# PEER expert loop: contiguous high, paired and low gate layout for the second product, with a matching fold of the half chunk

A Trainium2 kernel in raw Bass, reviewed for correctness before it was run.

## The reference

~~~python
import math
import jax
import jax.numpy as jnp
from jax import lax
import numpy as np
D_MODEL = 1024
BATCH = 1
SEQ = 512
DEPTH = 1
ATTN_HEADS = 8
HEAD_DIM = 64
ATTN_WIDTH = ATTN_HEADS * HEAD_DIM
MOBA_BLOCK = 256
MOBA_TOPK = 3
MOBA_QCHUNK = 128
REL_BUCKETS = 32
REL_MAX_DISTANCE = 2048
GMLP_WIDTH = D_MODEL // 2
GMLP_GROUPS = 8
GMLP_GROUP_DIM = GMLP_WIDTH // GMLP_GROUPS
GMLP_CHUNK = 128
PEER_HEADS = 8
PEER_NKEYS = 128
PEER_EXPERTS = PEER_NKEYS * PEER_NKEYS
PEER_QDIM = 128
PEER_HALF = PEER_QDIM // 2
PEER_TOPK = 16
PEER_TOKCHUNK = 128
IN_WIDTH = 3 * ATTN_WIDTH + 2 * GMLP_WIDTH + 2 * D_MODEL
NORM_EPS = 1e-6
NEG_INF = -1e30
kernel_name = "hybrid_moba_gmlp_peer_block"
def rms_norm(x, g):
    xf = x.astype(jnp.float32)
    y = xf * lax.rsqrt(jnp.mean(xf * xf, axis=-1, keepdims=True) + NORM_EPS)
    return (y * g.astype(jnp.float32)).astype(x.dtype)
def layer_norm(x, g, b):
    xf = x.astype(jnp.float32)
    mu = jnp.mean(xf, axis=-1, keepdims=True)
    xc = xf - mu
    var = jnp.mean(xc * xc, axis=-1, keepdims=True)
    y = xc * lax.rsqrt(var + NORM_EPS) * g.astype(jnp.float32) + b.astype(jnp.float32)
    return y.astype(x.dtype)
def t5_bucket(rel):
    max_exact = REL_BUCKETS // 2
    n = jnp.maximum(rel, 0)
    nf = jnp.maximum(n, max_exact).astype(jnp.float32)
    large = max_exact + (jnp.log(nf / max_exact) / math.log(REL_MAX_DISTANCE / max_exact)
                         * (REL_BUCKETS - max_exact)).astype(jnp.int32)
    large = jnp.minimum(large, REL_BUCKETS - 1)
    return jnp.where(n < max_exact, n, large)
def moba_attention(q, k, v, rel_bias):
    B, S, H, dh = q.shape
    nb = -(-S // MOBA_BLOCK)
    pad = nb * MOBA_BLOCK - S
    q = q.transpose(0, 2, 1, 3)
    k = jnp.pad(k.transpose(0, 2, 1, 3), ((0, 0), (0, 0), (0, pad), (0, 0)))
    v = jnp.pad(v.transpose(0, 2, 1, 3), ((0, 0), (0, 0), (0, pad), (0, 0)))
    kb = k.reshape(B, H, nb, MOBA_BLOCK, dh)
    vb = v.reshape(B, H, nb, MOBA_BLOCK, dh)
    scale = dh ** -0.5
    q_blk = jnp.arange(S) // MOBA_BLOCK
    n_slots = min(MOBA_TOPK, nb - 1)
    if n_slots > 0:
        k_mean = jnp.mean(kb.astype(jnp.float32), axis=3)
        score = jnp.einsum('bhsd,bhnd->bhsn', q.astype(jnp.float32), k_mean)
        fully_past = jnp.arange(nb)[None, :] < q_blk[:, None]
        score = jnp.where(fully_past, score, NEG_INF)
        _, sel = lax.top_k(score, n_slots)
    else:
        sel = jnp.zeros((B, H, S, 0), jnp.int32)
    sel_valid = jnp.arange(n_slots)[None, :] < q_blk[:, None]
    nc = S // MOBA_QCHUNK
    q_c = q.reshape(B, H, nc, MOBA_QCHUNK, dh).transpose(2, 0, 1, 3, 4)
    sel_c = sel.reshape(B, H, nc, MOBA_QCHUNK, n_slots).transpose(2, 0, 1, 3, 4)
    valid_c = sel_valid.reshape(nc, MOBA_QCHUNK, n_slots)
    rb = rel_bias.T.astype(jnp.float32)
    b_ix = jnp.arange(B)[:, None, None]
    h_ix = jnp.arange(H)[None, :, None]
    offs = jnp.arange(MOBA_BLOCK)
    def one_chunk(args):
        qc, selc, validc, ci = args
        q_pos = ci * MOBA_QCHUNK + jnp.arange(MOBA_QCHUNK)
        own = (ci * MOBA_QCHUNK) // MOBA_BLOCK
        k_own = lax.dynamic_index_in_dim(kb, own, axis=2, keepdims=False)
        v_own = lax.dynamic_index_in_dim(vb, own, axis=2, keepdims=False)
        rel = q_pos[:, None] - (own * MOBA_BLOCK + offs)[None, :]
        lg = (jnp.einsum('bhqd,bhkd->bhqk', qc, k_own).astype(jnp.float32) * scale
              + rb[:, t5_bucket(rel)])
        logits = [jnp.where(rel >= 0, lg, NEG_INF)]
        for j in range(n_slots):
            idx = selc[..., j]
            k_j = kb[b_ix, h_ix, idx]
            rel_j = q_pos[:, None] - (idx[..., None] * MOBA_BLOCK + offs)
            lg = (jnp.einsum('bhqd,bhqkd->bhqk', qc, k_j).astype(jnp.float32) * scale
                  + rb[h_ix[..., None], t5_bucket(rel_j)])
            logits.append(jnp.where(validc[:, j][:, None], lg, NEG_INF))
        p = jax.nn.softmax(jnp.concatenate(logits, axis=-1), axis=-1).astype(vb.dtype)
        out = jnp.einsum('bhqk,bhkd->bhqd', p[..., :MOBA_BLOCK], v_own)
        for j in range(n_slots):
            v_j = vb[b_ix, h_ix, selc[..., j]]
            out = out + jnp.einsum('bhqk,bhqkd->bhqd',
                                   p[..., (j + 1) * MOBA_BLOCK:(j + 2) * MOBA_BLOCK], v_j)
        return out
    out = lax.map(one_chunk, (q_c, sel_c, valid_c, jnp.arange(nc)))
    return out.transpose(1, 0, 3, 2, 4).reshape(B, S, H * dh)
def spatial_gating(z_u, z_v, ln_g, ln_b, w_s, b_s):
    B, S, _ = z_u.shape
    u = jax.nn.gelu(z_u)
    v = layer_norm(jax.nn.gelu(z_v), ln_g, ln_b)
    nch = S // GMLP_CHUNK
    vc = v.reshape(B, nch, GMLP_CHUNK, GMLP_GROUPS, GMLP_GROUP_DIM)
    causal = jnp.tril(jnp.ones((GMLP_CHUNK, GMLP_CHUNK), dtype=bool))
    w = jnp.where(causal, w_s, jnp.zeros((), w_s.dtype)).astype(v.dtype)
    mixed = jnp.einsum('gts,bnsgc->bntgc', w, vc) + b_s.T[:, :, None].astype(v.dtype)
    return u * mixed.reshape(B, S, GMLP_WIDTH)
def token_mixing(h, w_in, gmlp_ln_g, gmlp_ln_b, gmlp_w_s, gmlp_b_s, rel_bias,
                 w_branch_attn, w_branch_gmlp, w_out):
    B, S, _ = h.shape
    proj = h @ w_in
    a3 = 3 * ATTN_WIDTH
    cuts = [ATTN_WIDTH, 2 * ATTN_WIDTH, a3, a3 + GMLP_WIDTH, a3 + 2 * GMLP_WIDTH,
            a3 + 2 * GMLP_WIDTH + D_MODEL]
    q, k, v, z_u, z_v, g_attn, g_gmlp = jnp.split(proj, cuts, axis=-1)
    heads = (B, S, ATTN_HEADS, HEAD_DIM)
    y_attn = moba_attention(q.reshape(heads), k.reshape(heads), v.reshape(heads), rel_bias)
    y_gmlp = spatial_gating(z_u, z_v, gmlp_ln_g, gmlp_ln_b, gmlp_w_s, gmlp_b_s)
    merged = (jax.nn.sigmoid(g_attn) * (y_attn @ w_branch_attn)
              + jax.nn.sigmoid(g_gmlp) * (y_gmlp @ w_branch_gmlp))
    return merged @ w_out
def peer_ffn(h, w_query, sub_keys, expert_u, expert_v):
    B, S, D = h.shape
    T = B * S
    x = h.reshape(T, D)
    q = (x @ w_query).reshape(T, PEER_HEADS, 2, PEER_HALF).astype(jnp.float32)
    sk = sub_keys.astype(jnp.float32)
    s1 = jnp.einsum('thd,kd->thk', q[:, :, 0], sk[0])
    s2 = jnp.einsum('thd,kd->thk', q[:, :, 1], sk[1])
    v1, i1 = lax.top_k(s1, PEER_TOPK)
    v2, i2 = lax.top_k(s2, PEER_TOPK)
    cand = (v1[..., :, None] + v2[..., None, :]).reshape(T, PEER_HEADS, PEER_TOPK * PEER_TOPK)
    sc, flat = lax.top_k(cand, PEER_TOPK)
    e = (jnp.take_along_axis(i1, flat // PEER_TOPK, axis=-1) * PEER_NKEYS
         + jnp.take_along_axis(i2, flat % PEER_TOPK, axis=-1))
    g = jax.nn.softmax(sc, axis=-1).astype(h.dtype)
    nchunk = T // PEER_TOKCHUNK
    def one_chunk(args):
        xc, ec, gc = args
        u = expert_u[ec]
        a = jax.nn.gelu(jnp.einsum('cd,chkd->chk', xc, u))
        return jnp.einsum('chk,chkd->cd', gc * a, expert_v[ec])
    out = lax.map(one_chunk, (x.reshape(nchunk, PEER_TOKCHUNK, D),
                              e.reshape(nchunk, PEER_TOKCHUNK, PEER_HEADS, PEER_TOPK),
                              g.reshape(nchunk, PEER_TOKCHUNK, PEER_HEADS, PEER_TOPK)))
    return out.reshape(B, S, D)
def setup_inputs(seed: int = 0) -> dict:
    key = jax.random.key(seed)
    ks = jax.random.split(key, 24)
    f32 = jnp.float32
    L = DEPTH
    def nrm(k, shape, scale):
        return jax.random.normal(k, shape, f32) * scale
    return {
        "x": nrm(ks[0], (BATCH, SEQ, D_MODEL), 1.0),
        "c": nrm(ks[1], (BATCH, D_MODEL), 1.0),
        "ada_w": nrm(ks[2], (L, D_MODEL, 6 * D_MODEL), 0.5 * D_MODEL ** -0.5),
        "ada_b": nrm(ks[3], (L, 6 * D_MODEL), 0.02),
        "pre_g1": 1.0 + nrm(ks[4], (L, D_MODEL), 0.02),
        "post_g1": 1.0 + nrm(ks[5], (L, D_MODEL), 0.02),
        "w_in": nrm(ks[6], (L, D_MODEL, IN_WIDTH), D_MODEL ** -0.5),
        "gmlp_ln_g": 1.0 + nrm(ks[7], (L, GMLP_WIDTH), 0.02),
        "gmlp_ln_b": nrm(ks[8], (L, GMLP_WIDTH), 0.02),
        "gmlp_w_s": nrm(ks[9], (L, GMLP_GROUPS, GMLP_CHUNK, GMLP_CHUNK), GMLP_CHUNK ** -0.5),
        "gmlp_b_s": 1.0 + nrm(ks[10], (L, GMLP_GROUPS, GMLP_CHUNK), 0.02),
        "rel_bias": nrm(ks[11], (REL_BUCKETS, ATTN_HEADS), 0.5),
        "w_branch_attn": nrm(ks[12], (L, ATTN_WIDTH, D_MODEL), ATTN_WIDTH ** -0.5),
        "w_branch_gmlp": nrm(ks[13], (L, GMLP_WIDTH, D_MODEL), GMLP_WIDTH ** -0.5),
        "w_out": nrm(ks[14], (L, D_MODEL, D_MODEL), D_MODEL ** -0.5),
        "pre_g2": 1.0 + nrm(ks[15], (L, D_MODEL), 0.02),
        "post_g2": 1.0 + nrm(ks[16], (L, D_MODEL), 0.02),
        "peer_w_query": nrm(ks[17], (L, D_MODEL, PEER_HEADS * PEER_QDIM), D_MODEL ** -0.5),
        "peer_sub_keys": nrm(ks[18], (L, 2, PEER_NKEYS, PEER_HALF), PEER_HALF ** -0.5),
        "peer_u": nrm(ks[19], (L, PEER_EXPERTS, D_MODEL), D_MODEL ** -0.5),
        "peer_v": nrm(ks[20], (L, PEER_EXPERTS, D_MODEL), D_MODEL ** -0.5),
    }
def reference(x, c, ada_w, ada_b, pre_g1, post_g1, w_in, gmlp_ln_g, gmlp_ln_b,
              gmlp_w_s, gmlp_b_s, rel_bias, w_branch_attn, w_branch_gmlp, w_out,
              pre_g2, post_g2, peer_w_query, peer_sub_keys, peer_u, peer_v):
    cond = jax.nn.silu(c)
    for l in range(DEPTH):
        mod = cond @ ada_w[l] + ada_b[l]
        sh1, sc1, gt1, sh2, sc2, gt2 = jnp.split(mod[:, None, :], 6, axis=-1)
        h = rms_norm(x, pre_g1[l]) * (1.0 + sc1) + sh1
        y = token_mixing(h, w_in[l], gmlp_ln_g[l], gmlp_ln_b[l], gmlp_w_s[l], gmlp_b_s[l],
                         rel_bias, w_branch_attn[l], w_branch_gmlp[l], w_out[l])
        x = x + gt1 * rms_norm(y, post_g1[l])
        h = rms_norm(x, pre_g2[l]) * (1.0 + sc2) + sh2
        y = peer_ffn(h, peer_w_query[l], peer_sub_keys[l], peer_u[l], peer_v[l])
        x = x + gt2 * rms_norm(y, post_g2[l])
    return x
_drawn_inputs = setup_inputs
def setup_inputs(seed=0):
    import zlib
    import numpy as np
    out = dict(_drawn_inputs(seed))
    spreads = {}
    factors = {'gmlp_ln_g': 3.466, 'gmlp_ln_b': 3.648, 'gmlp_b_s': 2.87, 'post_g2': 8.0}
    for name, (base, spread) in spreads.items():
        noise = np.random.default_rng([zlib.crc32(name.encode()), seed]).standard_normal(out[name].shape)
        drawn = base * np.exp(spread * noise) if base else spread * noise
        out[name] = jnp.asarray(drawn.astype(out[name].dtype))
    for name, factor in factors.items():
        out[name] = (out[name] * factor).astype(out[name].dtype)
    return out
~~~

## The kernel before

This version passed the check below.

Parts that the change does not touch are left out, as marked.

~~~python
from contextlib import ExitStack
import math
import numpy as np
import concourse.bass as bass
from concourse import mybir
P = 128
D = 1024
S = 512
NT = S // P
KD = D // P
HALF = 512
H, DH = 8, 64
AW = H * DH
GW = D // 2
G, GD = 8, 64
BUCKETS, MAX_DIST = 32, 2048
PH, NK, QD = 8, 128, 128
TOPK = 16
EPS = 1e-6
NEG = -1e30
LOWEST = -3.0e38
F32 = mybir.dt.float32
F32R = mybir.dt.float32r
U32 = mybir.dt.uint32
ALU = mybir.AluOpType
ACT = mybir.ActivationFunctionType
AX = mybir.AxisListType.X
N_ADA, N_IN = 6 * D // HALF, (3 * AW + 2 * GW + 2 * D) // HALF
ADA_COLS = 4
ADA_ORDER = [0, 2, 1, 3] + list(range(ADA_COLS, N_ADA))
IN_ORDER = [0, 1, 4, 2, 3] + list(range(5, N_IN))
BLOCKS = [("in", b) for b in IN_ORDER] + [(kind, b) for kind in ("branch", "out") for b in range(2)]
SLOT = {block: (n + 1) % 2 for n, block in enumerate(BLOCKS[:N_IN])}
SLOT |= {("branch", 0): 0, ("branch", 1): 1, ("out", 0): 2, ("out", 1): 0}
TURN = {block: sum(SLOT[other] == SLOT[block] for other in BLOCKS[:n]) for n, block in enumerate(BLOCKS)}
RING = 3
PAIRS = [(block, q) for two in (range(2), range(2, 4)) for block in BLOCKS[:2] for q in two] \
    + [(block, q) for block in BLOCKS[2:N_IN + 2] for q in range(4)]
PAIR_NO = {pair: p for p, pair in enumerate(PAIRS)}
THIRD_HI = 18
# ... lines 41 to 53 left out
GRP, XGRP = 4, 2
EXTRA = (1, 3)
PART = 3
ROWS = GRP + XGRP
DT = NT - 1
EX = P // 2
DS = DT * P - EX
STEP = 4
N_STEP = NK // STEP
RUN, AHEAD_AT = 16, 9
N_RUN = NK // RUN
BEGUN = 2
BEGUN_WITH = {61 + 2 * n: (n // 4, n % 4) for n in range(8)}
# ... lines 67 to 81 left out
PIECES = ((0, 3, TOPK), (3, 8, 4), (8, TOPK, 1))
FROM = [sum((i1 - i0) * nj for i0, i1, nj in PIECES[:n]) for n in range(4)]
CANDS = FROM[3]
PAST = FROM[1] // 4 - 3
EARLY = 24
PICKS_WITH = EARLY - 4
OWN, SPLIT = NT - 1, NT - 2
POOL_ROWS = (0, 2, 0, 1)
# ... lines 90 to 104 left out
LATE_COLS = [("col", 1), ("col", 3)]
# ... lines 106 to 114 left out
LOW, HIGH = (0, 1, 2, 3), (4, 5, 6, 7)
# ... lines 116 to 147 left out
BESIDE = [("sc", 2, q) for q in range(4)] + [("pq", 3, f) for f in range(2)] \
    + [("sc", 3, q) for q in range(4)] + [("kT", t) for t in range(1, DT)]
place(BESIDE, range(4))
AHEAD = [(k, part) for k in range(N_RUN) for part in range(4)]
AHEAD_WITH = {}
for _g in range(4, EARLY):
    AHEAD_WITH[_g] = [AHEAD.pop(0) for _ in range(min(len(AHEAD), 1 if _g < 10 else 2))]
AHEAD_OUT = {_g + 1: k for _g in AHEAD_WITH for k, part in AHEAD_WITH[_g] if part == 3}
WITH_GROUP = [("match", 2, 0)] + [("query", 3, n) for n in range(PH)] + [("match", 3, 0)]
NORMS = [(0, t) for t in range(NT)] + [(k, t) for t in range(NT) for k in (1, 2)]
NORM_NO = {norm: n + 1 for n, norm in enumerate(NORMS)}
def build(nc, x, c, ada_w, ada_b, rows_g, w_in, ln_gb, w_s, b_s, rel, w_branch, w_out, w_query, keys,
  u_exp, u_by_key, v_exp, hot, ident_in, anti_in, out):
    bias_dram = nc.dram_tensor("bias_scratch", [H, 2 * S], F32, kind="Internal").ap()
    ctx = ExitStack()
    with ctx:
        def sb(name, shape, dt=F32):
            return ctx.enter_context(nc.sbuf_tensor(name, shape, dt))
        def sem(name):
            return ctx.enter_context(nc.semaphore(name))
# ... lines 168 to 205 left out
        gains = at("gains", 0, [P, 3, D])
        ada_blk = at("ada_blk", 175.5, [P, 2, KD, HALF])
        gg = at("gg", 191.5, [P, NT, D])
        h2_own = at("h2_own", 20, [P, D])
# ... lines 210 to 214 left out
        h2T = at("h2T", 119.5, [P, KD, S])
        wq = at("wq", 135.5, [P, 2, KD, HALF])
        cands = at("cands", 167.5, [P, PH, CANDS])
        top = at("top", 171, [P, 2 * PH, TOPK])
# ... lines 219 to 241 left out
        split_at = 183.5
        h2_hi = at("h2_hi", split_at, [P, KD, DS], F32R)
        h2_lo = at("h2_lo", split_at + 10, [P, KD, DS], F32R)
        picksT = at("picksT", 178.5, [P, 3, DS])
        h2x = at("h2x", 203.5, [P, D])
        idx_by = at("idx_by", 182.25, [P, NK // GRP, ROWS], U32)
        ex_picks = at("ex_picks", 183, [P, 2, EX])
        gate_by = at("gate_by", 175.5, [P, NK // GRP, ROWS])
        first_hot1 = [at(f"first_hot1_{r}", kb, [P, 4, P]) for r, kb in enumerate((109.5, 111.5))]
# ... lines 251 to 255 left out
        lane_i = at("lane_i", 174.5, [P, P], mybir.dt.int32)
        lane = at("lane", 175, [P, P])
        staged = [at("staged0", 35.5, [P, NK, P]), at("staged1", 99.5, [P, NK, P]), at("staged2", 67.5, [P, NK, EX])]
        u_raw = at("u_raw", 35.5, [P, STEP, KD, P])
        v_raw = at("v_raw", 51.5, [P, STEP, D])
        w_row = at("w_row", 131.5, [P, STEP, DS])
        u_hi = at("u_hi", 137.5, [P, 2, KD, P], F32R)
        u_lo = at("u_lo", 145.5, [P, 2, KD, P], F32R)
        v_hi = at("v_hi", 153.5, [P, 2, D], F32R)
        v_lo = at("v_lo", 161.5, [P, 2, D], F32R)
        gel = at("gel", 169.5, [P, 2, DS])
        gated = at("gated", 172.5, [P, 2, DS])
        g_both = at("g_both", 177, [P, 2, DS, 2], F32R)
        u_rows = [at(f"u_rows{s}", 99.5 + 4 * s, [P, D]) for s in range(ROWS)]
        v_rows = [at(f"v_rows{s}", kb, [P, D]) for s, kb in enumerate((0, 4, 8, 12, 123.5, 127.5))]
        x_back = at("x_back", 35.5, [P, NT, D])
        u_early = [at(f"u_early{s}", 4 * s, [P, KD, P]) for s in range(4)]
        a_out = [at(f"a_out{s}", 28 + 1.25 * s, [P, DS]) for s in range(3)]
        a_early = at("a_early", 32.5, [P, DS])
        h2T_kept = at("h2T_kept", 0, [P, KD, DS])
        gel_begun = [at(f"gel_begun{c}", 12 + 1.25 * c, [P, DS]) for c in range(BEGUN)]
        acc_x = at("acc_x", 24, [P, D])
        fold = at("fold", 32, [P, 2, EX])
        y_out = at("y_out", 99.5, [P, DT, D])
        y_parts = at("y_parts", 111.5, [P, D])
        junk3 = at("junk3", 115.5, [P, D])
        tiny = small[:, 224:256]
        idx_u, idx_v = tiny[:, 0:ROWS].bitcast(U32), tiny[:, ROWS:2 * ROWS].bitcast(U32)
        dots, dots_gelu, coef = (tiny[:, n * ROWS:(n + 1) * ROWS] for n in (2, 3, 4))
        y_sq, y_rstd = tiny[:, 0:7], tiny[:, 7:11]
        def y_bank(t, f):
            return (banks[2 * t + f] if t < DT - 1 else banks[6 + f])[:, :]
        def mod(row):
            return gate2[:, :] if row == 5 else mods3[:, row - 2, :]
        def cols(a, n=1):
            return small[:, a:a + n]
        sumsq, ms, rstd = (lambda k, t: cols(4 * k + t)), (lambda k, t: cols(16 + 4 * k + t)), \
            (lambda k, t: cols(32 + 4 * k + t))
        mhalf = cols(48)
        one = cols(49)
        four_picks = small[:, 216:224].rearrange("p (a j) -> p a j", a=2)
        bs = cols(52, G)
        bn, mv = (lambda t: cols(60 + 6 * t, 6)), (lambda t: cols(84 + 2 * t, 2))
# ... lines 299 to 308 left out
        banks = [ctx.enter_context(nc.psum_tensor(f"bank{i}", [P, HALF], F32)) for i in range(8)]
        bank_full = [sem(f"bank_full{i}") for i in range(8)]
        bank_free = [sem(f"bank_free{i}") for i in range(8)]
        def bank(*job):
            return banks[PLACES[job][0]]
        def take(eng, *job):
            eng.wait_ge(bank_full[PLACES[job][0]], PLACES[job][1] + 1)
# ... lines 316 to 351 left out
        picked, merge_read, own_gelu_done = (
            sem(n) for n in ("picked", "merge_read", "own_gelu_done"))
        w_stored = [sem(f"w_stored{i}") for i in range(2)]
        w_upper_stored = sem("w_upper_stored")
        x_saved, x_returned = sem("x_saved"), sem("x_returned")
        u_raw_in, v_raw_in, w_row_in = ([sem(f"{n}{q}") for q in range(STEP)]
                                        for n in ("u_raw_in", "v_raw_in", "w_row_in"))
        u_hi_done, u_lo_done, v_hi_done, v_lo_done, a_full, gel_done, gated_done, g_hi_done, g_lo_done, v_done = (
            sem(n) for n in ("u_hi_done", "u_lo_done", "v_hi_done", "v_lo_done", "a_full", "gel_done",
                             "gated_done", "g_hi_done", "g_lo_done", "v_done"))
        y_full, y_squared, y_normed = sem("y_full"), sem("y_squared"), sem("y_normed")
        h2x_in, ex_ready, ex_in, ex_placed = (sem(n) for n in ("h2x_in", "ex_ready", "ex_in", "ex_placed"))
        fold_ready, parts_copied, folded = sem("fold_ready"), sem("parts_copied"), sem("folded")
        idx_u_set, idx_v_set, u_rows_in, v_rows_in, u_rows_used, v_rows_used = (
            [sem(f"{n}{part}") for part in range(ROWS // PART)]
            for n in ("idx_u_set", "idx_v_set", "u_rows_in", "v_rows_in", "u_rows_used", "v_rows_used"))
        coef_tick, acc_tick = sem("coef_tick"), sem("acc_tick")
        a_early_full, a_copied, a_saved, a_early_in = (
            sem(n) for n in ("a_early_full", "a_copied", "a_saved", "a_early_in"))
        chunks_summed, mods_ready = sem("chunks_summed"), sem("mods_ready")
        out_ready, out_stored = sem("out_ready"), sem("out_stored")
        dve_tick, pool_passed, scores_read = sem("dve_tick"), sem("pool_passed"), sem("scores_read")
        w_dram = nc.dram_tensor("w_scratch", [P, SPLIT, NK, P], F32, kind="Internal").ap()
        x_dram = nc.dram_tensor("x_scratch", [S, D], F32, kind="Internal").ap()
        DS_GROUPS = P // 4
        ALL_GROUPS = DS // 4
        v_rows_by = v_exp.rearrange("(i b) d -> b i d", b=NK)
        class Blocks:
            def __init__(self, array, axis):
                self.array, self.axis = array, axis
            def __getitem__(self, b):
                at_b = slice(b, b + 1) if isinstance(b, int) else bass.ds(b, 1)
                if self.axis == 0:
                    return self.array[at_b].rearrange("o p n -> (o p) n")
# ... lines 386 to 388 left out
        a_dram = nc.dram_tensor("a_scratch", [N_RUN, P, DS], F32, kind="Internal").ap()
# ... lines 390 to 392 left out
        def pair_done(eng, p):
# ... lines 394 to 396 left out
            else:
                eng.wait_ge(pairs_used, sum(not jobs_of(r)[2] for r in range(p + 1)))
        def landed(eng, block, halves=(0, 1)):
            for half in halves:
# ... lines 401 to 411 left out
        def w_src(kind, b):
            return sources[kind][:, b * HALF:(b + 1) * HALF].rearrange("(k p) n -> p k n", p=P)
        block = ctx.enter_context(nc.Block())
        @block.sync
        def _(sp):
            sp.dma_start(ccol, c).then_inc(c_in, 16)
            sp.dma_start(ident[:, :], ident_in).then_inc(ident_landed, 16)
            sp.dma_start(col_src[0:16, :], ada_b[0:2 * D].rearrange("(r p) -> r p", p=P)).then_inc(col_in, 16)
            sp.dma_start(col_src[16:24, :], rows_g[0:D].rearrange("(r p) -> r p", p=P)).then_inc(col_in, 16)
# ... lines 421 to 487 left out
            def load_gates(q, b):
                sp.dma_start(w_row[:, q, 0:DS - EX].rearrange("p (t n) -> p t n", t=SPLIT), w_rows[b]).then_inc(w_row_in[q], 16)
            def store_gates(t):
                sp.wait_ge(w_staged, DS_GROUPS * (t + 1))
# ... lines 492 to 504 left out
            sp.wait_ge(a_early_full, N_RUN)
            sp.dma_start(h2T_kept, h2T[:, :, 0:DS]).then_inc(x_saved, 16)
            sp.wait_ge(scores_read, NT)
            for half in range(2):
                sp.dma_start(h2x[half * EX:(half + 1) * EX], h2[SPLIT][EX:P]).then_inc(h2x_in, 16)
            sp.wait_ge(picks_ready, SPLIT + 1)
            sp.wait_ge(ex_ready, 1)
            for half in range(2):
                rows, cut = slice(half * EX, (half + 1) * EX), slice(half * EX, (half + 1) * EX)
                sp.dma_start(ex_picks[rows, 0], starts[EX:P, cut]).then_inc(ex_in, 16)
                sp.dma_start(ex_picks[rows, 1], picks[SPLIT][EX:P, 2, cut]).then_inc(ex_in, 16)
            store_gates(0)
            sp.wait_ge(w_stored[0], 16)
# ... lines 518 to 548 left out
            for t in range(DT):
                for f in range(2):
                    half = slice(f * HALF, (f + 1) * HALF)
                    sp.wait_ge(out_ready, 2 * t + f + 2)
                    sp.dma_start(out[0, t * P:(t + 1) * P, half], y_out[:, t, half]).then_inc(out_stored, 16)
            sp.wait_ge(out_stored, 16 * (2 * DT + 1))
        @block.gpsimd
        def _(pool):
# ... lines 557 to 631 left out
            stored(pool, ("kT", 1))
            def late_rows(lo, hi):
                with pool.Fori(lo, hi) as m:
                    for n in range(2):
# ... lines 636 to 663 left out
            link(pool.tensor_scalar(y_sq[:, 2 * DT:2 * DT + 1], y_sq[:, 2 * DT:2 * DT + 1], 1.0, D * EPS,
                                    ALU.mult, ALU.add))
            pool.tensor_tensor(y_rstd[:, DT:DT + 1], y_sq[:, 2 * DT:2 * DT + 1], mhalf, ALU.pow).then_inc(y_normed, 1)
            for t in range(DT):
                pool.wait_ge(y_squared, 2 * t + 3)
# ... lines 669 to 672 left out
        def _(pe):
# ... lines 674 to 929 left out
            def first_begun(c, part):
                o = banks[4 + c][:, 0:DS]
                if part == 0:
                    pe.wait_ge(x_saved, 16 * (NT + 1))
# ... lines 934 to 958 left out
            def first(n, c):
# ... lines 960 to 962 left out
                pe.wait_ge(u_lo_done, split(n, c + 1))
                if not isinstance(j, int) or j >= 2:
                    pe.wait_ge(gel_done, j - 1)
                o = banks[6 + r][:, 0:DS]
                for k in range(KD):
                    pe.matmul(o, u_hi[:, r, k], h2_hi[:, k], start=(k == 0), stop=False)
                    pe.matmul(o, u_hi[:, r, k], h2_lo[:, k], start=False, stop=False)
                    last = pe.matmul(o, u_lo[:, r, k], h2_hi[:, k], start=False, stop=(k == KD - 1))
                last.then_inc(a_full, 1)
            def second(n, c):
                j, r = n * RUN + c, c % 2
                pe.wait_ge(v_lo_done, j + 1)
                pe.wait_ge(g_lo_done, j + 1)
                is_first, is_last = (isinstance(j, int) and j == n for n in (0, NK - 1))
                both = g_both[:, r, DS - EX:DS].rearrange("p t a -> p (t a)")
                for f in range(2):
                    o, half = banks[2 * (DT - 1) + f][:, :], slice(f * HALF, (f + 1) * HALF)
                    pe.matmul(o, both, v_hi[:, r, half], start=is_first, stop=False)
                    last = pe.matmul(o, both, v_lo[:, r, half], start=False, stop=is_last)
                if is_last:
                    last.then_inc(y_full, 1)
                for t in range(DT - 1):
                    hi, lo = (g_both[:, r, t * P:(t + 1) * P, a] for a in range(2))
                    for f in range(2):
                        o, half = banks[2 * t + f][:, :], slice(f * HALF, (f + 1) * HALF)
                        pe.matmul(o, hi, v_hi[:, r, half], start=is_first, stop=False)
                        pe.matmul(o, hi, v_lo[:, r, half], start=False, stop=False)
                        last = pe.matmul(o, lo, v_hi[:, r, half], start=False, stop=is_last)
                    if is_last:
                        last.then_inc(y_full, 1)
                if not is_last:
                    last.then_inc(v_done, 1)
            pe.wait_ge(w_staged, ALL_GROUPS)
            pe.wait_ge(h2_lo_done, 1)
            first(0, BEGUN)
            for c in range(RUN):
                if c >= BEGUN:
                    first(0, c + 1)
                second(0, c)
            with pe.Fori(1, N_RUN - 1) as n:
                for c in range(RUN):
                    first(n, c + 1)
                    second(n, c)
            for c in range(RUN):
                if c + 1 < RUN:
                    first(N_RUN - 1, c + 1)
                second(N_RUN - 1, c)
            pe.wait_ge(fold_ready, 1)
            pe.wait_ge(gel_done, NK)
            pe.wait_ge(v_rows_used[1], N_STEP)
            for f in range(2):
                half = slice(f * HALF, (f + 1) * HALF)
                pe.matmul(banks[6 + f][EX:P, :], fold[:, 1], acc_x[:, half], start=True, stop=True)
                pe.wait_ge(parts_copied, f + 1)
                pe.matmul(banks[6 + f][0:EX, :], fold[:, 0], y_parts[:, half], start=True, stop=True).then_inc(folded, 1)
        @block.scalar
        def _(act):
            def quads(a, t, f):
                return a[:, 4 * f:4 * f + 4, t * P:(t + 1) * P]
            def four(o):
                return o[:, :].rearrange("p (k t) -> p k t", k=4)
            def squares(k, t, a, spare):
                if NT * k + t:
                    act.wait_ge(sq_ready, NT * k + t)
                act.activation(spare, a, ACT.Square, accum_out=sumsq(k, t)).then_inc(sq_ready, 1)
            act.wait_ge(c_in, 16)
            act.activation(ecol, ccol, ACT.Exp, scale=-1.0).then_inc(cond_exp, 1)
# ... lines 1030 to 1032 left out
            for f in range(2):
                o = take(act, "ext", f)
                act.activation(ext[:, f * HALF:(f + 1) * HALF], o[0:H, :], ACT.Copy).then_inc(free("ext", f), 1)
            for t in range(NT):
                act.wait_ge(rstd_ready, t + 1)
                act.activation(nat[:, t, :], xr[:, t, :], ACT.Copy, scale=rstd(0, t)).then_inc(xn_ready, 1)
            for t in range(NT):
                for f in range(2):
                    o = take(act, "xT", t, f)
                    act.activation(quads(xnT, t, f), four(o), ACT.Copy).then_inc(free("xT", t, f), 1)
            def high(p):
                block, q = PAIRS[p]
                landed(act, block, (q // 2,))
                if hi_before(p) is not None:
                    pair_done(act, hi_before(p))
                act.activation(w_hi[hi_slot(p)], ring[:, SLOT[block], 2 * q:2 * q + 2], ACT.Copy).then_inc(w_hi_done, 1)
            def rows_high(q):
                act.wait_ge(h_scaled, q + 1)
                act.activation(hT_hi[:, 2 * q:2 * q + 2], xnT[:, 2 * q:2 * q + 2], ACT.Copy).then_inc(h_hi_done, 1)
            def out_of_banks(b):
                for j in range(4):
                    o = take(act, "in", b, j)
                    done = free("in", b, j)
                    if b == 0:
                        act.activation(qT[:, j, :], o[:, :], ACT.Copy, scale=DH ** -0.5).then_inc(done, 1)
                    elif b < 3:
                        act.activation((kT, va)[b - 1][:, j, :], o[:, :], ACT.Copy).then_inc(done, 1)
                    else:
                        act.activation((zu, zv)[b - 3][:, j, :], o[:, :], ACT.Gelu_apprx_tanh).then_inc(done, 1)
# ... lines 1062 to 1110 left out
            for m in range(H // 2):
# ... lines 1112 to 1122 left out
                for h in (2 * m, 2 * m + 1):
                    rows = slice(DH * (h % 2), DH * (h % 2) + DH)
                    o = take(act, "pv", h)
                    act.activation(ya_raw[rows, m, :], o[rows, :], ACT.Copy).then_inc(free("pv", h), 1)
                if more:
                    soft(m + 1, (2, 3))
                high(three_p + 1)
                stored(act, ("pv", 2 * m), ("pv", 2 * m + 1))
                act.activation(ya_hi[:, m], ya_raw[:, m], ACT.Copy).then_inc(ya_hi_done, 1)
                if m == 3:
                    gates(8)
                high(three_p + 2)
                if m < 2:
                    half = slice(2 * m, 2 * m + 2)
                    stored(act, *group("gT"))
                    act.activation(yg_hi[:, half], yg_raw[:, half], ACT.Copy).then_inc(yg_hi_done, 1)
            for p in range(38, 44):
                high(p)
            def merged_across(t):
                for f in range(2):
                    o = take(act, "mT", t, f)
                    act.activation(quads(mT, t, f), four(o), ACT.Copy, scale=0.5).then_inc(free("mT", t, f), 1)
            multiplied(act, ("pv", H - 1))
            merged_across(0)
            merged_across(1)
            def mixer_half(t, f):
                o = take(act, "y", t, f)
                act.activation(nat[:, t, f * HALF:(f + 1) * HALF], o[:, :], ACT.Copy).then_inc(free("y", t, f), 1)
            def mixer_out(t):
                mixer_half(t, 0)
# ... lines 1153 to 1173 left out
            def h2_across(t):
                for f in range(2):
                    o = take(act, "h2T", t, f)
                    act.activation(quads(h2T, t, f), four(o), ACT.Copy).then_inc(free("h2T", t, f), 1)
            def query(t, f):
                if t and f == 0:
# ... lines 1180 to 1183 left out
            def match_keys(t, some=range(4)):
# ... lines 1185 to 1188 left out
                for q in some:
                    o = take(act, "sc", t, q)
                    act.activation(scores[:, t % 2, 2 * q:2 * q + 2, :], o[:, :].rearrange("p (e k) -> p e k", e=2),
                                   ACT.Copy).then_inc(free("sc", t, q), 1)
            def picks_across(t):
                o = take(act, "kT", t)
# ... lines 1195 to 1224 left out
            def stage(g, r, t, at_token):
                act.wait_ge(w_full, g + 1)
                o = banks[6 + r][:, :].rearrange("p (t b) -> p b t", t=4)
                tokens = slice(at_token, at_token + 4) if isinstance(at_token, int) else bass.ds(at_token, 4)
                act.activation(staged[t][:, :, tokens], o, ACT.Copy).then_inc(w_staged, 1)
            def late_hots(m, t):
                n = m + (EARLY - EARLY // 4 + t * DS_GROUPS // 4 + 1)
# ... lines 1232 to 1236 left out
                act.activation(hot1[3], late_apart, ACT.Relu, bias=one, scale=-1.0).then_inc(hot1_act, 1)
            def stages(t, lo, hi):
                with act.Fori(lo, hi) as m:
                    for r in range(4):
# ... lines 1241 to 1264 left out
            for g in range(EARLY):
                stage(g, g % 2, 0, 4 * g)
                if g in AHEAD_OUT:
                    k = AHEAD_OUT[g]
                    act.wait_ge(a_early_full, k + 1)
                    if k >= 3:
                        act.wait_ge(a_saved, 16 * (k - 2))
                    act.activation(a_out[k % 3], banks[4 + k % 2][:, 0:DS], ACT.Copy).then_inc(a_copied, 1)
                if g + 2 < EARLY:
                    first_hots(g + 2)
# ... lines 1275 to 1285 left out
                if g == EARLY - 1:
                    act.wait_ge(h2x_in, 32)
                    act.activation(h2_hi, h2T[:, :, 0:DS], ACT.Copy).then_inc(h2_hi_done, 1)
            gates_exp(3)
            act.wait_ge(a_saved, 16 * N_RUN)
# ... lines 1291 to 1298 left out
            def u_high(n, c):
# ... lines 1300 to 1302 left out
                act.wait_ge(u_raw_in[q], 16 * u_turn(n, c))
                if not isinstance(j, int) or j > BEGUN:
                    act.wait_ge(a_full, computed(n, c - 1))
                act.activation(u_hi[:, r], u_raw[:, q], ACT.Copy).then_inc(u_hi_done, 1)
            def gelu_begun(c):
                act.wait_ge(a_full, c + 1)
                act.activation(gel_begun[c], banks[4 + c][:, 0:DS], ACT.Gelu_apprx_tanh).then_inc(gel_done, 1)
            stages(2, 0, 2)
            act.wait_ge(w_upper_stored, 16)
# ... lines 1312 to 1315 left out
            def v_high(n, c):
                j, q, r = n * RUN + c, c % STEP, c % 2
                act.wait_ge(v_raw_in[q], 16 * turn(n, c))
                if not isinstance(j, int) or j >= 2:
                    act.wait_ge(v_done, j - 1)
                act.activation(v_hi[:, r], v_raw[:, q], ACT.Copy).then_inc(v_hi_done, 1)
            def half_gates(n, c):
                j, q = n * RUN + c, c % STEP
                at_j = slice(j, j + 1) if isinstance(j, int) else bass.ds(j, 1)
                act.activation(w_row[:, q, DS - EX:DS], staged[SPLIT][:, at_j].rearrange("p o t -> p (o t)"), ACT.Copy)
            def block_step(n, c):
                b, r = n * RUN + c, c % 2
                if not begun_early(n, c):
                    if is_ahead(c):
                        act.wait_ge(a_early_in, n * 16 + 16)
                    else:
                        act.wait_ge(a_full, computed(n, c + 1))
                    if not isinstance(b, int) or b >= 2:
                        act.wait_ge(gated_done, b - 1)
                    act.activation(gel[:, r], a_early if is_ahead(c) else banks[6 + r][:, 0:DS], ACT.Gelu_apprx_tanh)\
                        .then_inc(gel_done, 1)
                if not isinstance(b, int) or 0 < b and b + 2 < NK:
                    u_high(n, c + 2)
                act.wait_ge(gated_done, b + 1)
                if not isinstance(b, int) or b >= 2:
                    act.wait_ge(v_done, b - 1)
                act.activation(g_both[:, r, :, 0], gated[:, r], ACT.Copy).then_inc(g_hi_done, 1)
                if not isinstance(b, int) or b + 1 < NK:
                    half_gates(n, c + 1)
                    v_high(n, c + 1)
            def own_gelu(n):
                act.wait_ge(u_rows_used[1], n + 1)
                act.activation(dots_gelu, dots, ACT.Gelu_apprx_tanh).then_inc(own_gelu_done, 1)
            v_high(0, 0)
            act.wait_ge(w_staged, ALL_GROUPS)
            half_gates(0, 0)
            for c in range(1, BEGUN):
                gelu_begun(c)
            def run(n):
                for c in range(RUN):
                    block_step(n, c)
                    first_rows = isinstance(n, int) and n == 0 and c < STEP
                    if c % STEP == (2 if first_rows else 1):
                        own_gelu(n * (RUN // STEP) + c // STEP)
            run(0)
            with act.Fori(1, N_RUN - 1) as n:
                run(n)
            run(N_RUN - 1)
            act.wait_ge(v_rows_used[1], N_STEP)
            act.wait_ge(sq_ready, sq[0])
            act.activation(junk3, acc0, ACT.Square, accum_out=y_sq[:, 2 * DT:2 * DT + 1]).then_inc(y_squared, 1)
            act.wait_ge(y_full, 1)
            for f in range(2):
                act.activation(y_parts[:, f * HALF:(f + 1) * HALF], banks[2 * (DT - 1) + f][:, :], ACT.Copy)\
                    .then_inc(parts_copied, 1)
            for t in range(DT):
                if t < DT - 1:
                    act.wait_ge(y_full, t + 2)
                for f in range(2):
                    if t == DT - 1:
                        act.wait_ge(folded, f + 1)
                    act.wait_ge(y_squared, 2 * t + f + 1)
                    act.activation(junk3[:, 0:HALF], y_bank(t, f), ACT.Square,
                                   accum_out=y_sq[:, 2 * t + f:2 * t + f + 1]).then_inc(y_squared, 1)
        @block.vector
        def _(dve):
            chain = [0]
            def link(ins):
                chain[0] += 1
                ins.then_inc(dve_chain, 1)
# ... lines 1386 to 1396 left out
            def plus_bias(b):
                o = take(dve, "ada", b)
                half = mod(b // 2)[:, (b % 2) * HALF:(b % 2 + 1) * HALF]
                dve.tensor_tensor(half, o[:, :], half, ALU.add).then_inc(free("ada", b), 1)
            def with_gain(row):
# ... lines 1402 to 1419 left out
            def column(b):
                o = take(dve, "col", b)
                at_b = slice(4 * (b % 2), 4 * (b % 2) + 4)
                if b < 2:
                    link(dve.tensor_tensor(shift_col[:, at_b], o[:, 0:4], ada_b_col[:, 0:KD][:, at_b], ALU.add))
# ... lines 1425 to 1439 left out
            def low(p):
# ... lines 1441 to 1443 left out
                dve.tensor_tensor(ring_lo[:, SLOT[block], two], ring[:, SLOT[block], two],
                                  w_hi[hi_slot(p)].bitcast(F32), ALU.subtract).then_inc(w_lo_done, 1)
            def zv_spread(t):
                stored(dve, ("in", 4, t))
# ... lines 1448 to 1534 left out
            for m in range(H // 2):
# ... lines 1536 to 1542 left out
                dve.wait_ge(ya_hi_done, m + 1)
                dve.tensor_tensor(ya_lo[:, m], ya_raw[:, m], ya_hi[:, m].bitcast(F32), ALU.subtract).then_inc(ya_lo_done, 1)
                if more:
                    normed(2 * m + 3)
# ... lines 1547 to 1735 left out
            def u_low(n, c):
# ... lines 1737 to 1739 left out
                dve.wait_ge(u_hi_done, split(n, c + 1))
                dve.tensor_tensor(u_lo[:, r], u_raw[:, q], u_hi[:, r].bitcast(F32), ALU.subtract)\
                    .then_inc(u_lo_done, 1)
            def four_groups(m):
# ... lines 1744 to 1756 left out
            dve.wait_ge(h2_hi_done, 1)
            dve.tensor_tensor(h2_lo, h2T[:, :, 0:DS], h2_hi.bitcast(F32), ALU.subtract).then_inc(h2_lo_done, 1)
            settled()
            dve.wait_ge(ex_in, 64)
# ... lines 1761 to 1776 left out
            def v_low(n, c):
                j, q, r = n * RUN + c, c % STEP, c % 2
                dve.wait_ge(v_hi_done, j + 1)
                dve.tensor_tensor(v_lo[:, r], v_raw[:, q], v_hi[:, r].bitcast(F32), ALU.subtract)\
                    .then_inc(v_lo_done, 1)
            def block_step(n, c):
                b, q, r = n * RUN + c, c % STEP, c % 2
                dve.wait_ge(gel_done, BEGUN if begun_early(n, c) else b + 1)
                dve.wait_ge(w_row_in[q], 16 * turn(n, c))
                dve.tensor_tensor(gated[:, r], gel_begun[c] if begun_early(n, c) else gel[:, r], w_row[:, q], ALU.mult)\
                    .then_inc(gated_done, 1)
                if not isinstance(b, int) or 0 < b and b + 2 < NK:
                    u_low(n, c + 2)
                dve.wait_ge(g_hi_done, b + 1)
                dve.tensor_tensor(g_both[:, r, :, 1], gated[:, r], g_both[:, r, :, 0].bitcast(F32), ALU.subtract)\
                    .then_inc(g_lo_done, 1)
            def next_values(n, c):
                b = n * RUN + c
                if not isinstance(b, int) or b + 1 < NK:
                    v_low(n, c + 1)
            def own(n, q):
                part = q % 2
                slots = range(part * PART, (part + 1) * PART)
                rows_in = 16 * PART
                if q < 2:
                    dve.wait_ge(u_rows_in[part], n * rows_in + rows_in)
                    for s in slots:
# ... lines 1804 to 1806 left out
                    return
                after_first = not isinstance(n, int) or n > 0
                if q == 2:
                    dve.wait_ge(own_gelu_done, n + 1)
                    if after_first:
                        dve.wait_ge(v_rows_used[1], n)
                    at_n = slice(n, n + 1) if isinstance(n, int) else bass.ds(n, 1)
                    dve.tensor_tensor(coef, dots_gelu, gate_by[:, at_n].rearrange("p o s -> p (o s)"), ALU.mult)\
                        .then_inc(coef_tick, 1)
                    dve.wait_ge(coef_tick, n + 1)
                dve.wait_ge(v_rows_in[part], n * rows_in + rows_in)
                for s in slots:
                    into = acc_x if s in EXTRA else acc0
                    if s == 1 and after_first:
                        dve.wait_ge(acc_tick, n * 4 - 1)
# ... lines 1822 to 1836 left out
            dve.wait_ge(w_full, ALL_GROUPS)
            dve.memset(acc_x, 0.0).then_inc(ex_placed, 1)
            def blocks(n, some):
                for c in some:
# ... lines 1841 to 1843 left out
            block_step(0, 0)
            next_values(0, 0)
            block_step(0, 1)
            own(0, 0)
            next_values(0, 1)
            block_step(0, 2)
            own(0, 1)
            next_values(0, 2)
            block_step(0, 3)
            own(0, 2)
            own(0, 3)
            next_values(0, 3)
            two = ident.rearrange("p (t a) -> p t a", a=2)
            dve.tensor_tensor(fold[:, 0], two[:, :, 0], two[:, :, 1], ALU.add)
            dve.tensor_tensor(fold[:, 1], ident[:, 0:EX], ident[:, EX:P], ALU.add).then_inc(fold_ready, 1)
            blocks(0, range(STEP, RUN))
            with dve.Fori(1, N_RUN - 1) as n:
                blocks(n, range(RUN))
            blocks(N_RUN - 1, range(RUN))
            dve.wait_ge(v_rows_used[1], N_STEP)
            dve.wait_ge(y_normed, 1)
            dve.wait_ge(x_returned, 16 * NT)
            r = y_rstd[:, DT:DT + 1]
            link(dve.scalar_tensor_tensor(acc0, acc0, r, gate2, ALU.mult, ALU.mult))
            dve.tensor_tensor(acc0, x_back[:, OWN, :], acc0, ALU.add).then_inc(out_ready, 1)
            for t in range(DT):
                r = y_rstd[:, t:t + 1]
                dve.wait_ge(y_normed, t + 2)
                for f in range(2):
                    half = slice(f * HALF, (f + 1) * HALF)
                    link(dve.scalar_tensor_tensor(y_out[:, t, half], y_bank(t, f), r, gate2[:, half],
                                                  ALU.mult, ALU.mult))
                    dve.tensor_tensor(y_out[:, t, half], x_back[:, t, half], y_out[:, t, half], ALU.add)\
                        .then_inc(out_ready, 1)
def kernel(x, c, ada_w, ada_b, pre_g1, post_g1, w_in, gmlp_ln_g, gmlp_ln_b, gmlp_w_s, gmlp_b_s, rel_bias,
# ... lines 1879 to 1898 left out
    arrays = {k: np.ascontiguousarray(v) for k, v in arrays.items()}
    nc = bacc.Bacc("TRN2", target_bir_lowering=False, num_devices=1)
    args = [nc.dram_tensor(k, list(v.shape), F32, kind="ExternalInput").ap() for k, v in arrays.items()]
    out = nc.dram_tensor("out", [1, S, D], F32, kind="ExternalOutput").ap()
# ... lines 1903 to 1905 left out
~~~

## The change

The second product of each expert block takes the gates as a high and a low F32R part. They used to be interleaved element by element, so the stationary operands of the full chunks had a stride of two. The change stores each slot as one row of high gates, a 64-column gap and low gates. ScalarE copies the low gates of the last 64 tokens into the gap, so high and low of the half chunk form one contiguous 128-column operand. The half chunk's matmuls move to the end of each block behind a new semaphore `g_paired`, and one fold matrix that adds rows j and j+64 now serves both final reductions.

~~~diff
--- before.py
+++ after.py
@@ -264,9 +264,9 @@
         v_hi = at("v_hi", 153.5, [P, 2, D], F32R)
         v_lo = at("v_lo", 161.5, [P, 2, D], F32R)
         gel = at("gel", 169.5, [P, 2, DS])
         gated = at("gated", 172.5, [P, 2, DS])
-        g_both = at("g_both", 177, [P, 2, DS, 2], F32R)
+        g_all = at("g_all", 176.5, [P, 2, 2 * DS + EX], F32R)
         u_rows = [at(f"u_rows{s}", 99.5 + 4 * s, [P, D]) for s in range(ROWS)]
         v_rows = [at(f"v_rows{s}", kb, [P, D]) for s, kb in enumerate((0, 4, 8, 12, 123.5, 127.5))]
         x_back = at("x_back", 35.5, [P, NT, D])
         u_early = [at(f"u_early{s}", 4 * s, [P, KD, P]) for s in range(4)]
@@ -274,16 +274,22 @@
         a_early = at("a_early", 32.5, [P, DS])
         h2T_kept = at("h2T_kept", 0, [P, KD, DS])
         gel_begun = [at(f"gel_begun{c}", 12 + 1.25 * c, [P, DS]) for c in range(BEGUN)]
         acc_x = at("acc_x", 24, [P, D])
-        fold = at("fold", 32, [P, 2, EX])
+        fold = at("fold", 32, [P, EX])
         y_out = at("y_out", 99.5, [P, DT, D])
         y_parts = at("y_parts", 111.5, [P, D])
         junk3 = at("junk3", 115.5, [P, D])
         tiny = small[:, 224:256]
         idx_u, idx_v = tiny[:, 0:ROWS].bitcast(U32), tiny[:, ROWS:2 * ROWS].bitcast(U32)
         dots, dots_gelu, coef = (tiny[:, n * ROWS:(n + 1) * ROWS] for n in (2, 3, 4))
         y_sq, y_rstd = tiny[:, 0:7], tiny[:, 7:11]
+        def g_hi(r):
+            return g_all[:, r, 0:DS]
+        def g_pair(r):
+            return g_all[:, r, DS - EX:DS + EX]
+        def g_lo(r):
+            return g_all[:, r, DS + EX:2 * DS + EX]
         def y_bank(t, f):
             return (banks[2 * t + f] if t < DT - 1 else banks[6 + f])[:, :]
         def mod(row):
             return gate2[:, :] if row == 5 else mods3[:, row - 2, :]
@@ -360,9 +366,10 @@
             sem(n) for n in ("u_hi_done", "u_lo_done", "v_hi_done", "v_lo_done", "a_full", "gel_done",
                              "gated_done", "g_hi_done", "g_lo_done", "v_done"))
         y_full, y_squared, y_normed = sem("y_full"), sem("y_squared"), sem("y_normed")
         h2x_in, ex_ready, ex_in, ex_placed = (sem(n) for n in ("h2x_in", "ex_ready", "ex_in", "ex_placed"))
-        fold_ready, parts_copied, folded = sem("fold_ready"), sem("parts_copied"), sem("folded")
+        fold_ready, parts_copied, folded, g_paired = (
+            sem(n) for n in ("fold_ready", "parts_copied", "folded", "g_paired"))
         idx_u_set, idx_v_set, u_rows_in, v_rows_in, u_rows_used, v_rows_used = (
             [sem(f"{n}{part}") for part in range(ROWS // PART)]
             for n in ("idx_u_set", "idx_v_set", "u_rows_in", "v_rows_in", "u_rows_used", "v_rows_used"))
         coef_tick, acc_tick = sem("coef_tick"), sem("acc_tick")
@@ -973,26 +980,23 @@
                 j, r = n * RUN + c, c % 2
                 pe.wait_ge(v_lo_done, j + 1)
                 pe.wait_ge(g_lo_done, j + 1)
                 is_first, is_last = (isinstance(j, int) and j == n for n in (0, NK - 1))
-                both = g_both[:, r, DS - EX:DS].rearrange("p t a -> p (t a)")
-                for f in range(2):
-                    o, half = banks[2 * (DT - 1) + f][:, :], slice(f * HALF, (f + 1) * HALF)
-                    pe.matmul(o, both, v_hi[:, r, half], start=is_first, stop=False)
-                    last = pe.matmul(o, both, v_lo[:, r, half], start=False, stop=is_last)
-                if is_last:
-                    last.then_inc(y_full, 1)
                 for t in range(DT - 1):
-                    hi, lo = (g_both[:, r, t * P:(t + 1) * P, a] for a in range(2))
+                    hi, lo = (g[:, t * P:(t + 1) * P] for g in (g_hi(r), g_lo(r)))
                     for f in range(2):
                         o, half = banks[2 * t + f][:, :], slice(f * HALF, (f + 1) * HALF)
                         pe.matmul(o, hi, v_hi[:, r, half], start=is_first, stop=False)
                         pe.matmul(o, hi, v_lo[:, r, half], start=False, stop=False)
                         last = pe.matmul(o, lo, v_hi[:, r, half], start=False, stop=is_last)
                     if is_last:
                         last.then_inc(y_full, 1)
-                if not is_last:
-                    last.then_inc(v_done, 1)
+                pe.wait_ge(g_paired, j + 1)
+                for f in range(2):
+                    o, half = banks[2 * (DT - 1) + f][:, :], slice(f * HALF, (f + 1) * HALF)
+                    pe.matmul(o, g_pair(r), v_hi[:, r, half], start=is_first, stop=False)
+                    last = pe.matmul(o, g_pair(r), v_lo[:, r, half], start=False, stop=is_last)
+                last.then_inc(y_full if is_last else v_done, 1)
             pe.wait_ge(w_staged, ALL_GROUPS)
             pe.wait_ge(h2_lo_done, 1)
             first(0, BEGUN)
             for c in range(RUN):
@@ -1011,11 +1015,11 @@
             pe.wait_ge(gel_done, NK)
             pe.wait_ge(v_rows_used[1], N_STEP)
             for f in range(2):
                 half = slice(f * HALF, (f + 1) * HALF)
-                pe.matmul(banks[6 + f][EX:P, :], fold[:, 1], acc_x[:, half], start=True, stop=True)
+                pe.matmul(banks[6 + f][EX:P, :], fold, acc_x[:, half], start=True, stop=True)
                 pe.wait_ge(parts_copied, f + 1)
-                pe.matmul(banks[6 + f][0:EX, :], fold[:, 0], y_parts[:, half], start=True, stop=True).then_inc(folded, 1)
+                pe.matmul(banks[6 + f][0:EX, :], fold, y_parts[:, half], start=True, stop=True).then_inc(folded, 1)
         @block.scalar
         def _(act):
             def quads(a, t, f):
                 return a[:, 4 * f:4 * f + 4, t * P:(t + 1) * P]
@@ -1338,12 +1342,14 @@
                     u_high(n, c + 2)
                 act.wait_ge(gated_done, b + 1)
                 if not isinstance(b, int) or b >= 2:
                     act.wait_ge(v_done, b - 1)
-                act.activation(g_both[:, r, :, 0], gated[:, r], ACT.Copy).then_inc(g_hi_done, 1)
+                act.activation(g_hi(r), gated[:, r], ACT.Copy).then_inc(g_hi_done, 1)
                 if not isinstance(b, int) or b + 1 < NK:
                     half_gates(n, c + 1)
                     v_high(n, c + 1)
+                act.wait_ge(g_lo_done, b + 1)
+                act.activation(g_pair(r)[:, EX:P], g_lo(r)[:, DS - EX:DS].bitcast(F32), ACT.Copy).then_inc(g_paired, 1)
             def own_gelu(n):
                 act.wait_ge(u_rows_used[1], n + 1)
                 act.activation(dots_gelu, dots, ACT.Gelu_apprx_tanh).then_inc(own_gelu_done, 1)
             v_high(0, 0)
@@ -1363,15 +1369,13 @@
             run(N_RUN - 1)
             act.wait_ge(v_rows_used[1], N_STEP)
             act.wait_ge(sq_ready, sq[0])
             act.activation(junk3, acc0, ACT.Square, accum_out=y_sq[:, 2 * DT:2 * DT + 1]).then_inc(y_squared, 1)
-            act.wait_ge(y_full, 1)
+            act.wait_ge(y_full, DT)
             for f in range(2):
                 act.activation(y_parts[:, f * HALF:(f + 1) * HALF], banks[2 * (DT - 1) + f][:, :], ACT.Copy)\
                     .then_inc(parts_copied, 1)
             for t in range(DT):
-                if t < DT - 1:
-                    act.wait_ge(y_full, t + 2)
                 for f in range(2):
                     if t == DT - 1:
                         act.wait_ge(folded, f + 1)
                     act.wait_ge(y_squared, 2 * t + f + 1)
@@ -1787,9 +1791,9 @@
                     .then_inc(gated_done, 1)
                 if not isinstance(b, int) or 0 < b and b + 2 < NK:
                     u_low(n, c + 2)
                 dve.wait_ge(g_hi_done, b + 1)
-                dve.tensor_tensor(g_both[:, r, :, 1], gated[:, r], g_both[:, r, :, 0].bitcast(F32), ALU.subtract)\
+                dve.tensor_tensor(g_lo(r), gated[:, r], g_hi(r).bitcast(F32), ALU.subtract)\
                     .then_inc(g_lo_done, 1)
             def next_values(n, c):
                 b = n * RUN + c
                 if not isinstance(b, int) or b + 1 < NK:
@@ -1852,11 +1856,9 @@
             block_step(0, 3)
             own(0, 2)
             own(0, 3)
             next_values(0, 3)
-            two = ident.rearrange("p (t a) -> p t a", a=2)
-            dve.tensor_tensor(fold[:, 0], two[:, :, 0], two[:, :, 1], ALU.add)
-            dve.tensor_tensor(fold[:, 1], ident[:, 0:EX], ident[:, EX:P], ALU.add).then_inc(fold_ready, 1)
+            dve.tensor_tensor(fold, ident[:, 0:EX], ident[:, EX:P], ALU.add).then_inc(fold_ready, 1)
             blocks(0, range(STEP, RUN))
             with dve.Fori(1, N_RUN - 1) as n:
                 blocks(n, range(RUN))
             blocks(N_RUN - 1, range(RUN))
~~~

## The check

The check is the build for the chip, then a run in the instruction-level simulator with its race detector on. The run must end, and the outputs must be finite and agree with the reference within bounds. The ways it can end:

A. it passes
B. a data race: two accesses to the same memory (SBUF, PSUM or DRAM) that nothing orders, a PSUM bank conflict among them
C. a semaphore race: a wait that different increments can meet, or an increment or clear that is not ordered with a wait and can change what the wait sees
D. deadlock or hang: instructions wait on each other for ever, whether the build finds the cycle, the simulator stops, or the run times out
E. NaN or inf turns up in an output or on the way
F. wrong values: finite, but they differ from the reference by more than the check allows
G. a read of memory that was never written or still holds another tile's data, or an access out of bounds
H. the build refuses the kernel: no space, an operand or instruction that the hardware rules do not allow, or a check of the builder such as low-precision accumulation
I. the chip stops the program with an error

## The review, before the run

**Layout.** `DS` is 320 and `EX` is 64. `g_all` holds 2 × 704 fp32 words per partition, or 5.5 KiB, from 176.5 to 182.0 KiB. `gate_by` ends at 176.25 and `idx_by` starts at 182.25, so neither live neighbour is touched.

The half KiB from 176.5 to 177 is newly claimed, and some allocations are not shown. The first write, `g_hi(0)`, waits for `gated_done` 1. The DVE issues that after `ex_in` and `w_full, ALL_GROUPS`, so scratch of the selection phase should be dead by then.

**Indices.** `g_hi` is columns 0–319, `g_pair` is 256–383 and `g_lo` is 384–703. The first 64 columns of the pair are the high gates of tokens 256–319. The other 64 are columns 320–383, which ScalarE fills from `g_lo(r)[:, DS - EX:DS]`. Every column is written before it is read.

The output rows are therefore high in 0–63 and low in 64–127. `fold = ident[:, 0:EX] + ident[:, EX:P]` adds rows j and j+64, which fits the new order. `acc_x` already used that same matrix.

**Read after write.** PE reads `g_hi` and `g_lo` for t = 0, 1 after `g_lo_done` j+1, which follows `g_hi_done`. It reads the pair after `pe.wait_ge(g_paired, j + 1)`. ScalarE reads `g_lo` after `act.wait_ge(g_lo_done, b + 1)`. While PE works on t = 0, 1, ScalarE writes only columns 320–383, which those matmuls do not read.

**Slot reuse, block b against b−2.** ScalarE writes `g_hi(r)` after `v_done` b−1. `v_done` now sits on the last pair matmul, so it covers all PE reads of block b−2. PE had also waited for `g_paired` b−1, so the earlier ScalarE copy has ended. The DVE's overwrite of `g_lo(r)` follows `g_hi_done` b+1 and inherits both facts. `v_hi` and `v_lo` keep the same protection through `v_done`.

**Deadlock.** The doubtful place is the new ScalarE wait at the end of `block_step`.
- The DVE's `g_lo(b)` needs `gel`, `u_high(b+2)` and `g_hi(b)`. ScalarE issues all three earlier in the same step.
- Before `g_lo(b)` the DVE runs `v_low(b)`, whose `v_high(b)` came in ScalarE's step b−1.
- `v_high(b+1)` precedes the new wait and needs `v_done` b, so second(b−1). That needs `g_paired` b, issued at the end of ScalarE's step b−1.
- In the first rows, ScalarE's step 2 needs `g_lo_done` 3, issued by the DVE before `own(0, 1)`. Then `own_gelu(0)` needs `own(0, 1)`, which precedes the DVE's step 3. `own(0, 2)` comes after that.
- At b = 127 the copy lies outside the `b + 1 < NK` test, so `g_paired` reaches 128.

**Counts.** `v_done` still gets 127 increments. `y_full` gets two in the t loop and one on the pair, which is 3 = `DT`. `act.wait_ge(y_full, DT)` covers the pair and both full chunks, so dropping the per-chunk waits is safe.

**PSUM.** The pair keeps banks 4 and 5 with `start` only at j = 0. The readers of the early blocks in those banks finish first: `g_lo_done` 1 implies `gated_done` 1, which implies `gel_done` 2. No other accumulation group shares a bank with it. Banks 6 and 7 are folded as before, after `gel_done, NK` and `parts_copied`.

**Types and numerics.** The ScalarE and DVE outputs are F32R, and the bitcast inputs follow existing use. Copying an already rounded low part changes nothing. The products summed are the same as before.

**Builder.** One semaphore is added. The Trainium overview gives 256 per core, and the full count is not visible.

**Least trust:** the newly claimed bytes at 176.5 KiB, because not all allocations are shown, and then the added ScalarE wait. The visible order closes the wait and should close the bytes.

A 0.83, B 0.05, C 0.01, D 0.04, E 0.01, F 0.02, G 0.01, H 0.03, I 0.00

Forecast: A

## The result

The version passed the check. It also gave the right result on a Trainium2 chip.

## Why

The change alters where the gates lie, who fills one part of them, and when PE reads that part. Each of the three has its own guard.

**The pair operand.** A slot has 2 × 320 + 64 = 704 columns. High gates fill 0–319, the gap is 320–383, and low gates fill 384–703. `g_all[:, r, DS - EX:DS + EX]` is columns 256–383, so it holds the high gates of tokens 256–319 and then the copied low gates. PE reads it only after `pe.wait_ge(g_paired, j + 1)`. Without that line, PE could read the gap before ScalarE's copy, since `g_lo_done` says nothing about that copy.

**Slot reuse.** The pair matmuls now come last, and `last.then_inc(y_full if is_last else v_done, 1)` moved with them. ScalarE rewrites `g_hi(r)` for block b only after `act.wait_ge(v_done, b - 1)`, which covers every PE read of block b−2. PE had itself waited for `g_paired` b−1, so ScalarE's read of `g_lo(r)` in block b−2 is over too. The DVE writes `g_lo(r)` after `g_hi_done` b+1 and inherits this. Had the `v_done` increment stayed after the t loop, ScalarE could have overwritten the columns and `v_hi` values that the pair matmuls were still reading.

**The new ScalarE wait.** In ScalarE's `block_step` the order is `u_high`, `g_hi`, `half_gates` and `v_high`, then the wait on `g_lo_done` b+1, then the copy. In the DVE's `block_step`, the write of `g_lo` follows `u_low` and the wait on `g_hi_done` b+1. Everything that the DVE's `block_step` needs from ScalarE for `g_lo` therefore precedes ScalarE's wait; the `own` calls between the DVE's steps are a separate matter. Put before the `g_hi` activation, the wait would close a cycle: ScalarE would wait for `g_lo_done`, and the DVE for a `g_hi_done` that comes after that wait.

`v_high` for block b+1 waits for `v_done` b, hence for second(b−1), which needs `g_paired` b. ScalarE issues that increment at the end of its step b−1, so this wait points backward.

**Counts.** The copy stands outside `if not isinstance(b, int) or b + 1 < NK:`, so `g_paired` reaches 128. Inside that test it would stop at 127, and PE would wait for ever in the last block. `y_full` gets two increments from the t loop and one from the pair, which makes `DT` = 3.

**The final copy of the half chunk.** The pair now raises `y_full` last instead of first, and the wait became `act.wait_ge(y_full, DT)`. The old wait for 1 would have been met by the first full chunk. ScalarE could then have read banks 4 and 5 while PE still accumulated there.

**The fold.** High and low were in neighbouring columns and are now 64 apart. `ident[:, 0:EX] + ident[:, EX:P]` adds rows j and j+64. The old `fold[:, 0]` added rows 2j and 2j+1, which would now mix two tokens and give finite wrong values.

None of these slips was run. The pass and the chip run show that the version as a whole worked in those runs, not which guard was needed on them. The users of 176.5–177 KiB in left-out allocations, and the DVE's full order in `blocks`, are settled only by the result.

## On a chip

The version also gave the right result on a Trainium2 chip, so no difference from the simulator was seen. The skill's PSUM page says that colliding reads near the edge of the overlap window can return wrong data without an error, so one good run does not rule out every timing. Here the safety rests on the code's semaphores, such as `act.wait_ge(y_full, DT)` before banks 4 and 5 are read.

## The review in hindsight

The forecast was right. The deciding step was the walk through the added ScalarE wait: "ScalarE issues all three earlier in the same step". It was joined to the chain from `v_done` b through second(b−1) to `g_paired` b, and together these show that the new semaphore closes no cycle among the two `block_step` functions and `second` (for blocks begun early the Gelu comes before the step, not in it).

The counts were also worked with real numbers. `g_paired` was followed to 128 in the last block, and `y_full` was recounted after its order changed. The two-block reuse of a slot was closed by noticing where `v_done` now sits.

One gap is real. The interplay with `own_gelu` was traced only for the first rows, where it runs after step 2. In later rows it runs after the step where `c % STEP` is 1, and that case was not walked; part of the DVE's order for it is left out. The doubt about the half KiB at 176.5 was stated as open, and the run settled it.

## What to carry to other kernels

When an operation moves to the end of a block, move the increment that frees its inputs with it, and recheck every wait that relied on the old order of increments. When a layout changes from interleaved to blocked, follow it through to the matrix that later folds the rows. For a new wait on an in-order engine, list what the other side needs first and check that this engine issues all of it before the wait, in the last trip as well.
